# A change to a kernel

A Trainium2 kernel in Tile for eight cores. Each change is traced through the code before it is run; then its result is given, and at the end why.

## The inputs

From the reference program:

~~~python
D_MODEL = 1024
BATCH = 1
SEQ = 2048
DEPTH = 1
D_MIX = 2 * D_MODEL
D_SSD = D_MIX // 2
SSD_HEAD_DIM = 64
SSD_HEADS = D_SSD // SSD_HEAD_DIM
SSD_GROUPS = 2
HEADS_PER_GROUP = SSD_HEADS // SSD_GROUPS
D_STATE = 128
SSD_CONV = 4
CHUNK = 128
D_XBC = D_SSD + 2 * SSD_GROUPS * D_STATE
D_CF = D_MIX - D_SSD
CF_KERNEL = 31
D_FF = 4 * D_MODEL
D_IN_PROJ = D_SSD + D_XBC + SSD_HEADS + 2 * D_CF
EPS = 1e-5
kernel_name = "hymba_style_ssd_conformer_hybrid"
_first_inputs = setup_float32
_narrow_inputs = setup_float32
~~~

The reference program's inputs, by name, type and shape, before any split over the cores:

~~~text
x: bfloat16 [1, 2048, 1024]
c: bfloat16 [1, 1024]
w_ada: bfloat16 [1, 1024, 6144]
b_ada: bfloat16 [1, 6144]
norm_mix_w: bfloat16 [1, 1024]
w_in: bfloat16 [1, 1024, 4624]
conv_ssd_w: bfloat16 [1, 4, 1536]
conv_ssd_b: bfloat16 [1, 1536]
dt_bias: bfloat16 [1, 16]
a_log: bfloat16 [1, 16]
d_skip: bfloat16 [1, 16]
ssd_norm_w: bfloat16 [1, 1024]
conv_cf_w: bfloat16 [1, 31, 1024]
conv_cf_b: bfloat16 [1, 1024]
cf_ln_w: bfloat16 [1, 1024]
cf_ln_b: bfloat16 [1, 1024]
w_out: bfloat16 [1, 2048, 1024]
norm_mlp_w: bfloat16 [1, 1024]
w_mlp1: bfloat16 [1, 1024, 4096]
w_mlp2: bfloat16 [1, 4096, 1024]
norm_final_w: bfloat16 [1024]
~~~

## The kernel

This version passes the check below. Parts that the changes do not touch are left out, as marked.

~~~python
import contextlib
import random
import concourse.bass as bass
import concourse.tile as tile
from concourse import mybir
from concourse.kernels.custom_comms.operand import get_peer_info
from concourse.libnrt import ArmIdentity
F32 = mybir.dt.float32
BF = mybir.dt.bfloat16
AF = mybir.ActivationFunctionType
OP = mybir.AluOpType
AX = mybir.AxisListType
P = 128
D = 1024
KB = 8
T = 256
HALO = 4
UH = 32
UE = T + UH
TE = T + HALO
SEQ = 2048
DFF = 4096
NH = 16
EPS = 1e-5
GROUPS = [list(range(8))]
C_Z, C_XBC, C_DT, C_A, C_B, C_END = 0, 1024, 2560, 2576, 3600, 4624
def input_shard_spec():
    ax = ("core_a", "core_b", "hbm")
    return {
        "w_ada": (None, ax, None),
        "c": (None, ax),
    }
class Arena:
    def __init__(self, pool, limit):
        self.pool, self.limit, self.specs, self.off = pool, limit, {}, {}
    def want(self, name, shape, dtype, t0, t1, at=None):
        n = 1
        for s in shape[1:]:
            n *= s
        size = (n * mybir.dt.size(dtype) + 31) // 32 * 32
        self.specs[name] = (shape, dtype, t0, t1, size, at)
# ... lines 42 to 71 left out
    def __call__(self, name):
        shape, dtype, _, _, _, _ = self.specs[name]
        return self.pool.tile(list(shape), dtype, name=name, tag=name, offset=self.off[name])
def kernel(tc, ins, outs):
# ... lines 76 to 78 left out
    V, S, G, PE, SY = nc.vector, nc.scalar, nc.gpsimd, nc.tensor, nc.sync
    with (
        tc.tile_pool(name="big", bufs=1) as big,
# ... lines 82 to 84 left out
        tc.tile_pool(name="dram", bufs=1, space=bass.MemoryType.DRAM) as dram,
        contextlib.ExitStack() as stack,
    ):
        stack.enter_context(tc.manual_schedule(engines={mybir.EngineType.SP, mybir.EngineType.Pool, mybir.EngineType.DVE,
                                                       mybir.EngineType.Activation, mybir.EngineType.PE}))
        A = Arena(big, 207 * 1024)
        W = A.want
# ... lines 92 to 142 left out
        W("hT", [P, KB, TE], BF, 10, 84)
        W("dtv", [16, T], F32, 12, 24)
        W("la", [16, T], F32, 12, 24)
        W("acs", [16, T], F32, 12, 24)
        W("wst", [16, T], F32, 12, 24)
        W("onesr", [16, T], F32, 0, 24)
        W("acs3", [80, T], BF, 0, 62)
        W("midb", [16, T], BF, 12, 24)
        W("dgd", [16, 16], F32, 12, 24)
        W("acsr", [16, T], F32, 12, 24)
        W("selc", [80, 16], BF, 0, 62)
        W("tokp", [P, 6, 16], F32, 12, 62)
# ... lines 155 to 222 left out
        def ps(pool, shape, dtype=F32):
            tag = {id(pmm): "mm", id(pr): "r", id(pt): "t"}[id(pool)]
            tp_n[0] += 1
            return pool.tile(list(shape), dtype, tag=tag, name=f"{tag}{tp_n[0]}")
        SYNC = mybir.DependencyInfo(mybir.DependencyClass.Sync, mybir.DependencyReason.DATA)
        bulk_q = []
        def bulk(dst, src):
            ins_ = SY.dma_start(out=dst, in_=src)
            if len(bulk_q) >= 3:
                tc.add_manual_dep(ins_.ins, bulk_q[-3].ins.name, SYNC, reason="paced load")
            bulk_q.append(ins_)
            return ins_
        identf = A("identf")
        G.memset(identf[:], 0.0)
        G.affine_select(out=identf[:], in_=identf[:], compare_op=OP.not_equal, fill=1.0,
                        base=0, pattern=[[-1, P]], channel_multiplier=1)
        @contextlib.contextmanager
        def exchange(dst):
            with tc.collective(replica_groups=GROUPS, shared_outs=[dst], sems=1) as cc:
                def send(src, **kw):
                    inc = cc.remote_dma_broadcast_einops(dst, src, remote_sem=cc.sems[0], **kw)
                    cc.wait_inc(cc.sems[0], inc, acquire=[dst])
                yield send
        def mod_partial(wt, nblk):
            pm = ps(pt, [P, nblk])
            for j in range(nblk):
                PE.matmul(pm[:, j:j + 1], lhsT=wt[:, j * P:(j + 1) * P], rhs=cab[:, 0:1], start=True, stop=True)
            return pm
        mr0 = A("mr0")
        first_exchange = contextlib.ExitStack()
        send = first_exchange.enter_context(exchange(mr0[:, 0:8, :]))
        identb = A("identb")
        V.tensor_copy(identb[:], identf[:])
        smallf = A("smallf")
        V.memset(smallf[:, 0:4], 1.0)
        halom = A("halom")
        G.memset(halom[:], 1.0)
        G.memset(halom[:, 0:1], 0.0)
        mhalf = A("mhalf")
        G.memset(mhalf[:], -0.5)
        zero = A("zero")
        G.memset(zero[:], 0.0)
        epsc = A("epsc")
        G.memset(epsc[:], EPS)
        onesb = A("onesb")
        for j, v in enumerate((1.0, 1.0 / 512, 1.0 / D)):
            G.memset(onesb[:, j:j + 1], v)
        onesr = A("onesr")
        G.memset(onesr[:], 1.0)
        acs3 = A("acs3")
        G.memset(acs3[:], 0.0)
        selc = A("selc")
        G.memset(selc[:], 0.0)
        for base in (0, -32, -64):
            G.affine_select(out=selc[:], in_=selc[:], compare_op=OP.not_equal, fill=1.0,
                            base=base, pattern=[[-1, 16]], channel_multiplier=1)
        sel16 = A("sel16")
        V.tensor_reduce(out=sel16[:], in_=identf[:].rearrange("p (r q) -> p q r", q=16), axis=AX.X, op=OP.add)
        trim = A("trim")
        G.memset(trim[:], 1.0)
        G.affine_select(out=trim[:], in_=trim[:], compare_op=OP.is_ge, fill=0.0,
                        base=0, pattern=[[1, P]], channel_multiplier=-1)
        m32 = A("m32")
        G.memset(m32[:], 0.0)
        for base in (0, -32, -64, -96):
            G.affine_select(out=m32[:], in_=m32[:], compare_op=OP.not_equal, fill=0.5,
                            base=base, pattern=[[-1, 32]], channel_multiplier=1)
        ca, cin = A("ca"), A("cin")
        SY.dma_start(out=cin[:], in_=ins["c"].rearrange("o k -> k o"), allow_slow_non_contiguous=True)
        pid_s = nc.sync.partition_id()
        pid_v = nc.vector.partition_id()
        wada0, wada1 = A("wada0"), A("wada1")
        for q in range(2):
            S.dma_start(out=wada0[:, q * 1024:(q + 1) * 1024], in_=ins["w_ada"][0, :, q * 1024:(q + 1) * 1024])
        prow, prowb, prow2 = A("prow"), A("prowb"), A("prow2")
        r0 = 0
        PO = {}
        prm = []
        for nm, cnt in (("b_ada", 48), ("norm_mix_w", 8), ("norm_mlp_w", 8), ("conv_ssd_b", 12),
                        ("ssd_norm_w", 8), ("conv_cf_b", 8), ("cf_ln_w", 8), ("cf_ln_b", 8)):
            prm.append((nm, r0, cnt))
            PO[nm] = r0
            r0 += cnt
        def load_prm(eng, lst):
            for nm, r, cnt in lst:
                dst = prow[r:r + cnt, :] if r < 56 else prowb[r - 56:r - 56 + cnt, :]
                eng.dma_start(out=dst, in_=ins[nm][0, :].rearrange("(b p) -> b p", p=P))
        warm = A("warm")
        V.memset(warm[:], 0.0)
        S.activation(out=warm[:], in_=warm[:], func=AF.Exp)
        S.activation(out=ca[:, 0:1], in_=cin[:], func=AF.Tanh, scale=0.5)
        xt = A("xt")
        xh = A("xh")
        for t in range(2):
            SY.dma_start(out=xt[:, t, :], in_=x[0, bass.ds(pid_s * T + t * P, P), :])
        SY.dma_start(out=xh[:], in_=x[0, bass.ds((pid_s * T + (SEQ - HALO)) % SEQ, HALO), :])
        hml = A("hml")
        V.tensor_copy(hml[:], halom[:, bass.ds(pid_v, 1)])
        ccr = A("ccr")
        V.memset(ccr[0:1, :], 0.0)
        wxbc, wglu, wz = A("wxbc"), A("wglu"), A("wz")
        w3 = w_in[0].rearrange("(kb p) c -> p kb c", p=P)
        SY.dma_start(out=wxbc[:, :, 1536:1552], in_=w3[:, :, C_DT:C_A])
        hd, hdb = A("hd"), A("hdb")
        load_prm(SY, prm[0:2])
        SY.dma_start(out=prow2[:], in_=ins["conv_ssd_w"][0].rearrange("k (b p) -> (k b) p", p=P))
        V.tensor_scalar(out=ca[:, 1:2], in0=ca[:, 0:1], scalar1=0.5, scalar2=0.5, op0=OP.mult, op1=OP.add)
        cab = A("cab")
        V.tensor_tensor(out=cab[:, 0:1], in0=ca[:, 1:2], in1=cin[:], op=OP.mult)
        params = A("params")
        scw = A("scw")
        mod = A("mod")
        def warm_pe(n, cols, pool=pmm):
            pw = ps(pool, [P, 512])
            for _ in range(n):
                PE.matmul(pw[:, 0:cols], lhsT=wada0[:, 0:P], rhs=wada0[:, 0:cols], start=True, stop=True)
        def mod_finish(nblk, mr, lo):
            V.tensor_reduce(out=mod[:, lo:lo + nblk], in_=mr[:].rearrange("p r j -> p j r"), axis=AX.X, op=OP.add)
        mp0 = A("mp0")
        ms_copy = S.copy(mp0[:], mod_partial(wada0, 16)[:])
        warm_pe(3, 512)
        send(mp0[:], repeat="R p f -> S p R f")
        first_exchange.close()
        for j, nm in enumerate(("dt_bias", "a_log")):
            SY.dma_start(out=hdb[:, j:j + 1], in_=ins[nm][0, :].rearrange("(h o) -> h o", o=1),
                         allow_slow_non_contiguous=True)
        load_prm(SY, prm[2:4])
        first = bulk(wxbc[:, :, 1024:1280], w3[:, :, C_XBC + 1024:C_XBC + 1280])
        tc.add_manual_dep(first.ins, ms_copy.ins.name, SYNC, reason="behind the first exchange")
        bulk(wxbc[:, :, 1280:1536], w3[:, :, C_XBC + 1280:C_XBC + 1536])
        load_prm(SY, prm[4:8])
        for q in range(4):
            bulk(wxbc[:, :, q * 256:(q + 1) * 256], w3[:, :, C_XBC + q * 256:C_XBC + (q + 1) * 256])
            if q == 1:
                SY.dma_start(out=ccr[1:32, :], in_=ins["conv_cf_w"][0])
        for q in range(2):
            bulk(wada1[:, q * 2048:(q + 1) * 2048], ins["w_ada"][0, :, 2048 + q * 2048:4096 + q * 2048])
        ud = [dram.tile([n * P, UE], BF, name=f"ud{b}") for b, n in enumerate((4, 2, 2))]
        for u, n in zip(ud, (4, 2, 2)):
            SY.dma_start(out=u[:].rearrange("(i p) n -> p i n", p=P)[:, :, 0:UH], in_=zero[:, 0:n, :])
        dskip, dskipb = A("dskip"), A("dskipb")
        for hh in range(2):
            SY.dma_start(
                out=dskipb[hh * 64:(hh + 1) * 64, :],
                in_=ins["d_skip"][0, :].rearrange("(b h) -> h b", h=2)[hh:hh + 1, :].broadcast_to([64, 8]),
                allow_slow_non_contiguous=True)
        for q in range(4):
            for b, c0 in ((1, C_B), (0, C_A)):
                bulk(wglu[:, :, b * D + q * 256:b * D + (q + 1) * 256], w3[:, :, c0 + q * 256:c0 + (q + 1) * 256])
        for q in range(4):
            bulk(wz[:, :, q * 256:(q + 1) * 256], w3[:, :, q * 256:(q + 1) * 256])
        wo = [A("wo0"), A("wo1")]
        wov = ins["w_out"][0].rearrange("(kb p) c -> p kb c", p=P)
        def load_wo(i):
            for q in range(4):
                bulk(wo[i][:, 2 * q:2 * q + 2, :], wov[:, 8 * i + 2 * q:8 * i + 2 * q + 2, :])
        for q in (1, 0):
            load_wo(q)
        xs, xsh = A("xs"), A("xsh")
        sqj = A("sqj")
        ss = smallf
        def rstd_cols(dst, src, n, p=P):
            V.tensor_scalar(out=dst, in0=src, scalar1=EPS, scalar2=None, op0=OP.add)
            G.tensor_tensor(out=dst, in0=dst, in1=mhalf[0:p, 0:n], op=OP.pow)
        V.scalar_tensor_tensor(out=sqj[:], in0=xt[:, 0, :], scalar=1.0 / D, in1=xt[:, 0, :], op0=OP.mult, op1=OP.mult,
                               accum_out=ss[:, 0:1])
        S.activation(out=xs[:, 1, 0:512], in_=xt[:, 1, 0:512], func=AF.Square, scale=1.0 / 32, accum_out=ss[:, 1:2])
        rstd_cols(ss[:, 4:5], ss[:, 0:1], 1)
        V.scalar_tensor_tensor(out=sqj[:, 512:D], in0=xt[:, 1, 512:D], scalar=1.0 / D, in1=xt[:, 1, 512:D],
                               op0=OP.mult, op1=OP.mult, accum_out=ss[:, 3:4])
        S.activation(out=xsh[:], in_=xh[:], func=AF.Square, scale=1.0 / 32, accum_out=ss[0:HALO, 2:3])
        warm_pe(1, 512)
        pp = ps(pr, [P, 56], BF)
        PE.transpose(pp[:], prow[:], identb[0:56, 0:56])
        V.tensor_copy(params[:, 0:56], pp[:])
        V.tensor_copy(mr0[:, 8, :], pp[:, 0:16])
        pp2 = ps(pr, [P, 48], BF)
        PE.transpose(pp2[:], prow2[:], identb[0:48, 0:48])
        V.scalar_tensor_tensor(out=ss[:, 5:6], in0=ss[:, 1:2], scalar=EPS, in1=ss[:, 3:4], op0=OP.add, op1=OP.add)
        G.tensor_tensor(out=ss[:, 5:6], in0=ss[:, 5:6], in1=mhalf[:, 0:1], op=OP.pow)
        V.tensor_scalar(out=xs[:, 0, :], in0=xt[:, 0, :], scalar1=ss[:, 4:5], scalar2=None, op0=OP.mult)
        V.tensor_scalar(out=ss[0:HALO, 6:7], in0=ss[0:HALO, 2:3], scalar1=EPS, scalar2=None, op0=OP.add)
        G.tensor_tensor(out=ss[0:HALO, 6:7], in0=ss[0:HALO, 6:7], in1=mhalf[0:HALO, 0:1], op=OP.pow)
        G.tensor_tensor(out=ss[0:HALO, 6:7], in0=ss[0:HALO, 6:7], in1=hml[0:HALO, :], op=OP.mult)
        V.tensor_scalar(out=xs[:, 1, :], in0=xt[:, 1, :], scalar1=ss[:, 5:6], scalar2=None, op0=OP.mult)
        warm_pe(10, 128)
        KA, KV = (0, 1, 3, 6), (2, 4, 5, 7)
        pxs = [ps(pmm, [P, 4, T], BF) for _ in range(2)]
        pxh = ps(pr, [P, KB, HALO], BF)
        def x_view(k):
            return pxs[0][:, KA.index(k), :] if k in KA else pxs[1][:, KV.index(k), :]
        def x_cols(k, t):
            cs = slice(k * P, (k + 1) * P)
            if t < 0:
                PE.transpose(pxh[:, k, :], xsh[:, cs], identb[0:HALO, 0:HALO])
            else:
                PE.transpose(x_view(k)[:, t * P:(t + 1) * P], xs[:, t, cs], identb[:])
        for k in range(KB):
            x_cols(k, 0)
        for k in range(KB):
            x_cols(k, 1)
        mod_finish(16, mr0, 0)
        amlp, hm, hhf = A("amlp"), A("hm"), A("hhf")
        V.scalar_tensor_tensor(out=mod[:, 8:16], in0=mod[:, 8:16], scalar=1.0,
                               in1=params[:, PO["norm_mix_w"]:PO["norm_mix_w"] + 8], op0=OP.add, op1=OP.mult)
        V.tensor_scalar(out=hm[:, 0:8], in0=mod[:, 0:8], scalar1=hml[:], scalar2=None, op0=OP.mult)
        hT = A("hT")
        V.tensor_scalar(out=xsh[:], in0=xh[:], scalar1=ss[0:HALO, 6:7], scalar2=None, op0=OP.mult)
        for k in range(KB):
            x_cols(k, -1)
        warm_pe(1, 256, pr)
        def halo_cols():
            for j, (op, by) in enumerate(((OP.mult, mod[:, 8:16]), (OP.add, hm[:, 0:8]))):
                V.tensor_tensor(out=(hT if j else hhf)[:, :, 0:HALO], in0=(hhf if j else pxh)[:],
                                in1=by.unsqueeze(2).broadcast_to([P, KB, HALO]), op=op)
        halo_cols()
        for k in KA:
            S.activation(out=hT[:, k, HALO:TE], in_=x_view(k), func=AF.Identity, scale=mod[:, 8 + k:9 + k],
                         bias=mod[:, k:k + 1])
        V.tensor_copy(scw[:], pp2[:])
        dgx = A("dgx")
        PEM = [8, 9, 10, 11, 0, 2, 4, 6, 7]
        scm = scw[:].rearrange("p (k m) -> p m k", m=12)
        for i, m in enumerate(PEM):
            G.tensor_tensor(out=dgx[:, 4 * i:4 * i + 4, :], in0=identb[:].unsqueeze(1).broadcast_to([P, 4, P]),
                            in1=scm[:, m, :].unsqueeze(2).broadcast_to([P, 4, P]), op=OP.mult)
        for k in KV:
            V.tensor_scalar(out=hT[:, k, HALO:TE], in0=x_view(k), scalar1=mod[:, 8 + k:9 + k], scalar2=mod[:, k:k + 1],
                            op0=OP.mult, op1=OP.add)
        V.tensor_copy(hd[:, 0:2], hdb[:])
        S.activation(out=hd[:, 2:3], in_=hd[:, 1:2], func=AF.Exp)
        pdt = ps(pt, [16, T])
        xorder = [8, 9, 10, 11, 1, 0, 3, 2, 5, 4, 6, 7]
        pa2 = [ps(pmm, [P, 260]) for _ in range(2)]
        for k in range(KB):
            for j in range(2):
                m = xorder[j]
                PE.matmul(pa2[j][:], lhsT=wxbc[:, k, m * P:(m + 1) * P], rhs=hT[:, k, :],
                          start=(k == 0), stop=(k == KB - 1))
        xbT, xbS = A("xbT"), A("xbS")
        cb0 = PO["conv_ssd_b"]
        tokp = A("tokp")
        cva = [A("cva0"), A("cva1")]
        def xbc_proj(m, pa=None):
            if pa is None:
                pa = ps(pmm, [P, 260])
                for k in range(KB):
                    PE.matmul(pa[:], lhsT=wxbc[:, k, m * P:(m + 1) * P], rhs=hT[:, k, :],
                              start=(k == 0), stop=(k == KB - 1))
            if m not in PEM:
                cv = cva[m // 2 % 2]
                V.tensor_scalar(out=cv[:], in0=pa[:, 1:1 + T], scalar1=scw[:, m:m + 1], scalar2=None, op0=OP.mult)
                for k in range(1, 4):
                    V.scalar_tensor_tensor(out=cv[:], in0=pa[:, 1 + k:1 + k + T], scalar=scw[:, k * 12 + m:k * 12 + m + 1],
                                           in1=cv[:], op0=OP.mult, op1=OP.add)
                S.activation(out=xbS[:, m, :], in_=cv[:], func=AF.Silu, bias=params[:, cb0 + m:cb0 + m + 1])
            elif m % 2:
                S.copy(xbT[:, m, :], pa[:])
            else:
                V.tensor_copy(xbT[:, m, :], pa[:])
        for j in range(2):
            xbc_proj(xorder[j], pa2[j])
        for k in range(KB):
            PE.matmul(pdt[:], lhsT=wxbc[:, k, 1536:1552], rhs=hT[:, k, HALO:TE], start=(k == 0), stop=(k == KB - 1))
        dtv, la, acs, wst = (A(n) for n in ("dtv", "la", "acs", "wst"))
        S.activation(out=dtv[:], in_=pdt[:], func=AF.Softplus, bias=hd[:, 0:1])
        V.tensor_scalar(out=la[:], in0=dtv[:], scalar1=hd[:, 2:3], scalar2=-1.0, op0=OP.mult, op1=OP.mult)
        V.tensor_tensor_scan(out=acs[:], data0=onesr[:], data1=la[:], initial=0.0, op0=OP.mult, op1=OP.add)
        acsr, mid = A("acsr"), A("midb")
        Dt, dgd = A("Dt"), A("dgd")
        S.activation(out=wst[:], in_=acs[:], func=AF.Exp, scale=-1.0, bias=acs[:, T - 1:T])
        V.tensor_scalar(out=dgd[:], in0=identf[0:16, 0:16], scalar1=acs[:, T - 1:T], scalar2=None, op0=OP.mult)
        V.tensor_copy(acs3[0:16, :], acs[:])
        V.tensor_tensor(out=acsr[:], in0=acs[:], in1=acs3[0:16, :], op=OP.subtract)
        V.tensor_tensor(out=wst[:], in0=wst[:], in1=dtv[:], op=OP.mult)
        V.tensor_copy(acs3[32:48, :], acsr[:])
        V.tensor_copy(mid[:], acsr[:])
        V.tensor_tensor(out=acs3[64:80, :], in0=acsr[:], in1=mid[:], op=OP.subtract)
        pid_a = nc.scalar.partition_id()
        def xbc_conv(m):
            if m not in PEM:
                return
            pc = ps(pr, [P, T])
            for k in range(4):
                PE.matmul(pc[:], lhsT=dgx[:, PEM.index(m) * 4 + k, :], rhs=xbT[:, m, 1 + k:1 + k + T],
                          start=(k == 0), stop=(k == 3))
            S.activation(out=xbS[:, m, :], in_=pc[:], func=AF.Silu, bias=params[:, cb0 + m:cb0 + m + 1])
        def dt_rows():
            pD = ps(pt, [P, 16])
            PE.matmul(pD[:], lhsT=onesr[:, 0:P], rhs=dgd[:], start=True, stop=True)
            S.activation(out=Dt[:], in_=pD[:], func=AF.Exp)
            ptk = ps(pr, [P, 6, 16])
            for j, src in enumerate((acs, dtv, wst)):
                for t in range(2):
                    PE.transpose(ptk[:, 2 * j + t, :], src[:, t * P:(t + 1) * P], identf[0:16, 0:16])
            V.tensor_scalar(out=tokp[:, 0:2, :], in0=ptk[:, 0:2, :], scalar1=-1.0, scalar2=None, op0=OP.mult)
            V.tensor_copy(tokp[:, 2:6, :], ptk[:, 2:6, :])
        cw = A("cw")
        cwq = cw[:].rearrange("p (b q g) -> p b q g", q=4, g=8)
        def cw_copies():
            pcw = ps(pt, [P, 8, 32], BF)
            for b in range(8):
                PE.transpose(pcw[:, b, :], ccr[:, b * P:(b + 1) * P], identb[0:32, 0:32])
            for s in range(4):
                for q in range(4):
                    src = pcw[32 * q:32 * q + 32].rearrange("p b (g s) -> p b g s", s=4)[:, :, :, s]
                    S.copy(cwq[32 * s:32 * s + 32, :, q, :], src)
        cfw = A("cfw")
        def cfw_build(lo, hi):
            for h in range(lo, hi):
                G.tensor_tensor(out=cfw[:, h * 16:(h + 1) * 16, :],
                                in0=m32[:].unsqueeze(1).broadcast_to([P, 16, 32]),
                                in1=cw[:, h * 16:(h + 1) * 16].unsqueeze(2).broadcast_to([P, 16, 32]), op=OP.mult)
        for n_, m in enumerate(xorder):
            if n_ >= 2:
                xbc_proj(m)
            if n_ == 6:
                cw_copies()
            if n_ == 3:
                dt_rows()
                pp3 = ps(pr, [P, 52], BF)
                PE.transpose(pp3[:], prowb[:], identb[0:52, 0:52])
                V.tensor_copy(params[:, 56:108], pp3[:])
            if n_ >= 4:
                xbc_conv(xorder[n_ - 4])
        mp1, mr1 = A("mp1"), A("mr1")
        with exchange(mr1[:, 0:8, :]) as send:
            cfw_build(0, 8)
            V.tensor_copy(mp1[:], mod_partial(wada1, 32)[:])
            V.tensor_copy(mr1[:, 8, :], params[:, 16:48])
            send(mp1[:], repeat="R p f -> S p R f")
        for m in xorder[8:]:
            xbc_conv(m)
        V.tensor_copy(dskip[:], dskipb[:])
        cbm = A("cbm")
        btok = A("btok")
        pbt = ps(pt, [P, 4, P], BF)
        for g in range(2):
            for t in range(2):
                PE.transpose(pbt[:, 2 * g + t, :], xbS[:, 8 + g, t * P:(t + 1) * P], identb[:])
        V.tensor_copy(btok[:].rearrange("p g t n -> p (g t) n"), pbt[:])
        xdt, xw = A("xdt"), A("xw")
        pay, rcv = A("pay"), A("rcv")
        V.tensor_copy(pay[:, :, P:P + 4].bitcast(F32), Dt[:].rearrange("p (b h) -> p b h", h=2))
        pxts = []
        for t in range(2):
            pxt = ps(pmm, [P, D], BF)
            for b in range(8):
                PE.transpose(pxt[:, b * P:(b + 1) * P], xbS[:, b, t * P:(t + 1) * P], identb[:])
            pxts.append(pxt)
        def xscaled(dst, t, j):
            V.tensor_tensor(out=dst[:, t, :].rearrange("p (h d) -> p h d", d=64),
                            in0=pxts[t][:].rearrange("p (h d) -> p h d", d=64),
                            in1=tokp[:, j + t, :].unsqueeze(2).broadcast_to([P, 16, 64]), op=OP.mult)
        for t in range(2):
            xscaled(xw, t, 4)
        E, EA = A("E"), A("EA")
        segs = [A("seg0"), A("seg1")]
        y1 = A("y1")
        def e_rows(hp):
            pR = ps(pr, [P, 2, T])
            for j in range(2):
                h = 2 * hp + j
                PE.matmul(pR[:, j, :], lhsT=selc[:, h:h + 1].broadcast_to([80, P]), rhs=acs3[:], start=True, stop=True)
            sg = segs[hp % 2]
            for j in range(2):
                h = 2 * hp + j
                for t in range(2):
                    V.tensor_scalar(out=sg[:, j, t, :], in0=pR[:, j, t * P:(t + 1) * P],
                                    scalar1=tokp[:, t, h:h + 1], scalar2=0.0, op0=OP.add, op1=OP.min)
            return pR
        def e_exps(hp, pR):
            S.activation(out=EA[:, 2 * hp:2 * hp + 2, :], in_=pR[:], func=AF.Exp)
            for j in range(2):
                h = 2 * hp + j
                S.activation(out=E[:, h, P:T], in_=pR[:, j, P:T], func=AF.Exp, bias=tokp[:, 0, h:h + 1])
            S.activation(out=E[:, 2 * hp:2 * hp + 2, :].rearrange("p h (b l) -> p h b l", l=P)[:, :, 0:3:2, :],
                         in_=segs[hp % 2][:], func=AF.Exp)
        def y_weights(hp):
            g = hp // 4
            V.tensor_tensor(out=E[:, 2 * hp:2 * hp + 2, :], in0=E[:, 2 * hp:2 * hp + 2, :],
                            in1=cbm[:, g:g + 1, :].broadcast_to([P, 2, 384]), op=OP.mult)
        def y_diag(hp):
            py = ps(pt, [P, T])
            for j in range(2):
                h = 2 * hp + j
                rows = slice(64 * j, 64 * j + 64)
                PE.matmul(py[rows, :], lhsT=xdt[:, 0, h * 64:(h + 1) * 64], rhs=E[:, h, 0:T],
                          start=True, stop=False)
                PE.matmul(py[rows, P:T], lhsT=xdt[:, 1, h * 64:(h + 1) * 64], rhs=E[:, h, T:384],
                          start=False, stop=True)
            V.scalar_tensor_tensor(out=y1[:, hp, :], in0=xbS[:, hp, :], scalar=dskip[:, hp:hp + 1],
                                   in1=py[:], op0=OP.mult, op1=OP.add)
        uT = A("uT")
        ths = [A("th0"), A("th1")]
        U4 = A("U4")
        w1 = {}
        w1v = ins["w_mlp1"][0].rearrange("(kb p) c -> p kb c", p=P)
        def load_w1(idx):
            for i in idx:
                w1[i] = A(f"w1_{i}")
                for h in range(2):
                    bulk(w1[i][:, 4 * h:4 * h + 4, :], w1v[:, 4 * h:4 * h + 4, i * 512:(i + 1) * 512])
        def u4_write(b, lo, hi):
            SY.dma_start(out=ud[b][:].rearrange("(i p) n -> p i n", p=P)[:, :, UH:UE], in_=uT[:, lo:hi, :])
            for arm in tc.SwitchCoreId([mybir.EngineType.Pool], n=512):
                chip = [ArmIdentity(k, n=512) for k in range(arm - arm % 8, arm - arm % 8 + 8)]
                by_rank = {a.logical % 8: a for a in chip}
                rank = arm.logical % 8
                if rank < 7:
                    to = get_peer_info(arm.pa, by_rank[rank + 1].pa)
                    hc.remote_dma_fused([bass.RemoteDMATransfer(
                        dma_engine_mask=to.peer_dma_mask,
                        pieces=[([bass.Src(uT[:, i, T - UH:T])],
                                 [bass.Dst(ud[b][(i - lo) * P:(i - lo + 1) * P, 0:UH], rid=to.peer_routing_id,
                                           pnc=to.peer_pid, write_sem=hc.sems[b].sem)]) for i in range(lo, hi)])])
                if rank:
                    hc.wait_inc(hc.sems[b], get_peer_info(by_rank[rank - 1].pa, arm.pa).peer_dma_mask.bit_count(),
                                acquire=[ud[b][:, 0:UH]])
        def u4_load(b, lo, hi):
            src = ud[b][:].rearrange("(g c) n -> c g n", c=32)
            for s in range(4):
                SY.dma_start(out=U4[32 * s:32 * s + 32, 4 * lo:4 * hi, :], in_=src[:, :, s + 1:s + 285])
        def ssd_scan():
            pre, hs = A("pre"), A("hs")
            G.memset(pre[:, 0, :], 0.0)
            dec = rcv[:, :, P:P + 4].bitcast(F32)
            G.tensor_copy(hs[:, 1, :], rcv[:, 0, 0:P])
            for j in range(1, 7):
                nxt = hs[:, j + 1, :]
                G.tensor_tensor(out=nxt.rearrange("p (h c) -> p h c", h=2), in0=hs[:, j, :].rearrange("p (h c) -> p h c", h=2),
                                in1=dec[:, j, :].unsqueeze(2).broadcast_to([P, 2, 64]), op=OP.mult)
                G.tensor_tensor(out=nxt, in0=nxt, in1=rcv[:, j, 0:P], op=OP.add)
            G.tensor_copy(pre[:, 1:8, :], hs[:, 1:8, :])
            inc = hc.remote_dma_broadcast_einops(hin[:], pre[:], remote_sem=hc.sems[3], rearrange="R p S f -> S p R f")
            hc.wait_inc(hc.sems[3], inc, acquire=[hin[:]])
        def glu_mm(i):
            pa = ps(pmm, [P, T])
            pb = ps(pmm, [P, T])
            for k in range(KB):
                PE.matmul(pb[:], lhsT=wglu[:, k, D + i * P:D + (i + 1) * P], rhs=hT[:, k, HALO:TE],
                          start=(k == 0), stop=(k == KB - 1))
            for k in range(KB):
                PE.matmul(pa[:], lhsT=wglu[:, k, i * P:(i + 1) * P], rhs=hT[:, k, HALO:TE],
                          start=(k == 0), stop=(k == KB - 1))
            return pa, pb
        for t in range(2):
            xscaled(xdt, t, 2)
        gmb = A("gmb")
        pR = e_rows(0)
        pab = glu_mm(0)
        with exchange(rcv[:]) as send:
            cfw_build(8, 10)
            for g in range(2):
                pS = ps(pr if g else pt, [P, 512])
                for t in range(2):
                    PE.matmul(pS[:], lhsT=btok[:, g, t, :], rhs=xw[:, t, g * 512:(g + 1) * 512],
                              start=(t == 0), stop=(t == 1))
                S.copy(pay[:, 4 * g:4 * g + 4, 0:P], pS[:].rearrange("p (b c) -> p b c", c=P))
            send(pay[:], rearrange="R p S f -> S p R f")
        cfw_build(10, 16)
        for g in range(2):
            pcb = ps(pt, [P, 384])
            Bt, Ct = xbS[:, 8 + g, :], xbS[:, 10 + g, :]
            PE.matmul(pcb[:, 0:T], lhsT=Bt[:, 0:P], rhs=Ct[:], start=True, stop=True)
            PE.matmul(pcb[:, T:384], lhsT=Bt[:, P:T], rhs=Ct[:, P:T], start=True, stop=True)
            V.tensor_tensor(out=cbm[:, g, 0:P], in0=pcb[:, 0:P], in1=trim[:], op=OP.mult)
            V.tensor_copy(cbm[:, g, P:T], pcb[:, P:T])
            V.tensor_tensor(out=cbm[:, g, T:384], in0=pcb[:, T:384], in1=trim[:], op=OP.mult)
        e_exps(0, pR)
        hin = A("hin")
        halo = contextlib.ExitStack()
        hc = halo.enter_context(tc.collective(replica_groups=GROUPS, shared_outs=[hin[:], *(u[:] for u in ud)], sems=4))
        for i in range(8):
            if i:
                pab = glu_mm(i)
            pa, pb = pab
            th = ths[i % 2]
            S.activation(out=th[:], in_=pb[:], func=AF.Tanh, scale=0.5)
            if i < 7:
                pR = e_rows(i + 1)
            V.scalar_tensor_tensor(out=uT[:, i, :], in0=th[:], scalar=1.0, in1=pa[:], op0=OP.add, op1=OP.mult)
            if i < 7:
                e_exps(i + 1, pR)
            if i == 3:
                u4_write(0, 0, 4)
            if i == 5:
                u4_write(1, 4, 6)
                u4_load(0, 0, 4)
            if i == 7:
                u4_write(2, 6, 8)
                u4_load(1, 4, 6)
                u4_load(2, 6, 8)
                halo.close()
                load_w1(range(0, 3))
            y_weights(i)
            if i == 2:
                ssd_scan()
            if i == 1:
                mod_finish(32, mr1, 16)
                V.scalar_tensor_tensor(out=amlp[:], in0=mod[:, 32:40], scalar=1.0,
                                       in1=params[:, PO["norm_mlp_w"]:PO["norm_mlp_w"] + 8], op0=OP.add, op1=OP.mult)
                V.tensor_copy(gmb[:], mod[:])
            if i >= 2:
                y_diag(i - 2)
        for hp in range(8):
            g = hp // 4
            G.tensor_tensor(out=EA[:, 2 * hp:2 * hp + 2, :], in0=EA[:, 2 * hp:2 * hp + 2, :],
                            in1=xbS[:, 10 + g:11 + g, :].broadcast_to([P, 2, T]), op=OP.mult)
        load_w1(range(3, 7))
        gmix, gmlp, wf = A("gmix"), A("gmlp"), A("wf")
        def gate_row(j):
            dst, col = ((gmix, 16), (gmlp, 40))[j // 2]
            half = j % 2
            pg = ps(pr, [P, 512])
            for b in range(4):
                bb = half * 4 + b
                PE.matmul(pg[:, b * P:(b + 1) * P],
                          lhsT=gmb[:, col + bb:col + bb + 1].broadcast_to([P, P]), rhs=identb[:],
                          start=True, stop=True)
            S.copy(dst[:, half * 512:(half + 1) * 512], pg[:])
        sz, uu = A("sz"), A("uu")
        ccb = PO["conv_cf_b"]
        def z_block(i):
            pz = ps(pmm, [P, T])
            for k in range(KB):
                PE.matmul(pz[:], lhsT=wz[:, k, i * P:(i + 1) * P], rhs=hT[:, k, HALO:TE],
                          start=(k == 0), stop=(k == KB - 1))
            S.activation(out=sz[:, i, :], in_=pz[:], func=AF.Silu)
        def cf_block(i):
            pc = ps(pmm, [P, T])
            for g in range(8):
                for q in range(4):
                    PE.matmul(pc[32 * q:32 * q + 32, :], lhsT=cfw[:, (i * 4 + q) * 8 + g, :],
                              rhs=U4[:, i * 4 + q, 4 * g:4 * g + T], start=(g == 0), stop=(g == 7))
            S.activation(out=uu[:, i, 0, :], in_=pc[:], func=AF.Identity, bias=params[:, ccb + i:ccb + i + 1])
            V.tensor_tensor(out=uu[:, i, 1, :], in0=uu[:, i, 0, :], in1=uu[:, i, 0, :], op=OP.mult)
        yg, ysq, rstdy, yo = A("yg"), A("ysq"), A("rstdy"), A("yo")
        sn = PO["ssd_norm_w"]
        yc, ycb, ucb = A("ycol"), A("ycb"), A("ucb")
        def y_off(hp):
            py = ps(pr, [P, T])
            for j in range(2):
                h = 2 * hp + j
                PE.matmul(py[64 * j:64 * j + 64, :], lhsT=hin[:, hp, 64 * j:64 * j + 64], rhs=EA[:, h, :],
                          start=True, stop=True)
            V.tensor_tensor(out=y1[:, hp, :], in0=y1[:, hp, :], in1=py[:], op=OP.add)
            G.tensor_tensor(out=yg[:, hp, :], in0=y1[:, hp, :], in1=sz[:, hp, :], op=OP.mult)
        def y_square(hp):
            V.tensor_tensor(out=ysq[:, hp:hp + 4, :], in0=yg[:, hp:hp + 4, :], in1=yg[:, hp:hp + 4, :], op=OP.mult)
        def y_stats(g):
            pyc = ps(pt, [P, 2])
            for t in range(2):
                for i in range(4):
                    PE.matmul(pyc[:, t:t + 1], lhsT=ysq[:, 4 * g + i, t * P:(t + 1) * P],
                              rhs=onesb[:, 1:2], start=(i == 0), stop=(i == 3))
            c0 = 4 * g
            V.tensor_scalar(out=yc[:, c0:c0 + 2], in0=pyc[:], scalar1=EPS, scalar2=None, op0=OP.add)
            G.tensor_tensor(out=ycb[:, 2 * g:2 * g + 2], in0=yc[:, c0:c0 + 2], in1=mhalf[:, 0:2], op=OP.pow)
        def y_out(g):
            c0 = 4 * g
            pyb = ps(pt, [P, T])
            for t in range(2):
                PE.matmul(pyb[:, t * P:(t + 1) * P], lhsT=ycb[:, 2 * g + t:2 * g + t + 1].broadcast_to([P, P]),
                          rhs=identb[:], start=True, stop=True)
            S.copy(rstdy[:, g, :], pyb[:])
            for i in range(4 * g, 4 * g + 4):
                V.scalar_tensor_tensor(out=yo[:, i, :], in0=yg[:, i, :], scalar=params[:, sn + i:sn + i + 1],
                                       in1=rstdy[:, g, :], op0=OP.mult, op1=OP.mult)
        uc = A("ucol")
        mean, rstdu = A("mean"), A("rstdu")
        ut, uo = A("ut"), A("uo")
        lw, lb = PO["cf_ln_w"], PO["cf_ln_b"]
        def u_stats():
            pst = ps(pt, [P, 4])
            for t in range(2):
                for j in range(2):
                    for i in range(8):
                        PE.matmul(pst[:, 2 * j + t:2 * j + t + 1], lhsT=uu[:, i, j, t * P:(t + 1) * P],
                                  rhs=onesb[:, 2:3], start=(i == 0), stop=(i == 7))
            V.tensor_copy(uc[:, 0:4], pst[:])
            V.tensor_tensor(out=uc[:, 4:6], in0=uc[:, 0:2], in1=uc[:, 0:2], op=OP.mult)
            V.tensor_tensor(out=uc[:, 6:8], in0=uc[:, 2:4], in1=uc[:, 4:6], op=OP.subtract)
            V.tensor_scalar(out=uc[:, 6:8], in0=uc[:, 6:8], scalar1=0.0, scalar2=EPS, op0=OP.max, op1=OP.add)
            V.tensor_copy(ucb[:, 0:2], uc[:, 0:2])
            G.tensor_tensor(out=ucb[:, 2:4], in0=uc[:, 6:8], in1=mhalf[:, 0:2], op=OP.pow)
        def u_rows():
            pbc = ps(pt, [P, 2, T])
            for j in range(2):
                for t in range(2):
                    c0 = 2 * j + t
                    PE.matmul(pbc[:, j, t * P:(t + 1) * P], lhsT=ucb[:, c0:c0 + 1].broadcast_to([P, P]), rhs=identb[:],
                              start=True, stop=True)
            V.tensor_copy(mean[:], pbc[:, 0, :])
            S.copy(rstdu[:], pbc[:, 1, :])
        def u_out(i):
            V.tensor_tensor(out=ut[:, i:i + 2, :], in0=uu[:, i:i + 2, 0, :],
                            in1=mean[:].unsqueeze(1).broadcast_to([P, 2, T]), op=OP.subtract)
            V.tensor_tensor(out=ut[:, i:i + 2, :], in0=ut[:, i:i + 2, :],
                            in1=rstdu[:].unsqueeze(1).broadcast_to([P, 2, T]), op=OP.mult)
            for j in (i, i + 1):
                S.activation(out=uo[:, j, :], in_=ut[:, j, :], func=AF.Silu, scale=params[:, lw + j:lw + j + 1],
                             bias=params[:, lb + j:lb + j + 1])
        for j in range(4):
            gate_row(j)
        y_diag(6)
        z_block(0)
        y_diag(7)
        for i in range(8):
            cf_block(i)
        SY.dma_start(out=wf[:], in_=ins["norm_final_w"].rearrange("(o d) -> o d", o=1).broadcast_to([P, D]))
        y_off(0)
        z_block(1)
        u_stats()
        y_off(1)
        z_block(2)
        y_off(2)
        u_rows()
        xr = A("xr")
        for i in range(3, 7):
            u_out(2 * i - 6)
            z_block(i)
            y_off(i)
            if i == 4:
                for t in range(2):
                    S.dma_start(out=xr[:, t, :], in_=x[0, bass.ds(pid_a * T + t * P, P), :])
            if i == 5:
                y_square(0)
        z_block(7)
        S.preload_act_table(AF.Sqrt)
        y_stats(0)
        y_off(7)
        load_w1(range(7, 8))
        acc = {}
        for t in range(2):
            for n in range(2):
                acc[t, n] = ps(pmm, [P, 512])
        def wout(t, n, half, lo=0, hi=8):
            src = uo if half else yo
            for kb in range(lo, hi):
                PE.matmul(acc[t, n][:], lhsT=src[:, kb, t * P:(t + 1) * P],
                          rhs=wo[half][:, kb, n * 512:(n + 1) * 512], start=(half == 1 and kb == 0),
                          stop=(half == 0 and kb == 7))
# ... lines 866 to 879 left out
        def load_w2(idx):
            for i in idx:
                w2[i] = A(f"w2_{i}")
                for h in range(2):
                    bulk(w2[i][:, 2 * h:2 * h + 2, :], w2v[:, i * 4 + 2 * h:i * 4 + 2 * h + 2, :])
# ... lines 885 to 887 left out
        FS = 12
        def mlp1(f, ts):
            pf = ps(pmm, [P, ts.stop - ts.start])
            for k in range(KB):
                PE.matmul(pf[:], lhsT=w1[f // 4][:, k, (f % 4) * P:(f % 4 + 1) * P], rhs=h2T[:, k, ts],
                          start=(k == 0), stop=(k == KB - 1))
            S.activation(out=hr[:, f % 4, ts], in_=pf[:], func=AF.Relu)
            V.tensor_tensor(out=hff[:, f, ts], in0=hr[:, f % 4, ts], in1=hr[:, f % 4, ts], op=OP.mult)
        def x2_add(t, n):
            cs = slice(n * 512, (n + 1) * 512)
            V.tensor_tensor(out=x2[:, t, cs], in0=acc[t, n][:], in1=gmix[:, cs], op=OP.mult)
            V.tensor_tensor(out=x2[:, t, cs], in0=x2[:, t, cs], in1=xr[:, t, cs], op=OP.add)
        def x2_sq(t, n):
            cs = slice(n * 512, (n + 1) * 512)
            S.activation(out=sqj2[:, cs], in_=x2[:, t, cs], func=AF.Square, scale=1.0 / 32,
                         accum_out=ss[:, 24 + 2 * t + n:25 + 2 * t + n])
        def x2_norm(t):
            V.tensor_tensor(out=ss[:, 8 + t:9 + t], in0=ss[:, 24 + 2 * t:25 + 2 * t], in1=ss[:, 25 + 2 * t:26 + 2 * t], op=OP.add)
            S.activation(out=ss[:, 10 + t:11 + t], in_=ss[:, 8 + t:9 + t], func=AF.Sqrt, bias=epsc[:, 0:1])
            V.reciprocal(out=ss[:, 10 + t:11 + t], in_=ss[:, 10 + t:11 + t])
            V.tensor_scalar(out=xs2[:, t, :], in0=x2[:, t, :], scalar1=ss[:, 10 + t:11 + t], scalar2=None, op0=OP.mult)
# ... lines 909 to 963 left out
        def gate_w2(eng, k):
            wk = w2[k // 4][:, k % 4, :]
            eng.tensor_tensor(out=wk, in0=wk, in1=gmlp[:], op=OP.mult)
# ... lines 967 to 969 left out
        G.tensor_copy(x2hl[:, 0, :], x2b[2][:])
        G.tensor_tensor(out=x2hl[:, 1, :], in0=x2b[2][:], in1=x2hl[:, 0, :], op=OP.subtract)
        for f in range(FS, 32):
            mlp1(f, slice(0, T))
# ... lines 974 to 995 left out
        def mm_half(n):
            a2 = ps(pmm, [P, 512])
            cs = slice(n * 512, (n + 1) * 512)
            for k in range(32):
                PE.matmul(a2[:], lhsT=hff[:, k, 0:P], rhs=w2[k // 4][:, k % 4, cs],
                          start=(k == 0), stop=(k == 31))
            return a2
        def add_half(n, a2):
            cs = slice(n * 512, (n + 1) * 512)
            V.tensor_tensor(out=mo[:, cs], in0=a2[:], in1=x2[:, 0, cs], op=OP.add)
            S.activation(out=sqj2[:, cs], in_=mo[:, cs], func=AF.Square, scale=1.0 / 32, accum_out=ss[:, 16 + n:17 + n])
        def mm_part(u, k0, k1, a3):
            t0, nt, nq = pieces[u]
            nc_ = D // nq
            if u == 2 and k0 == 0:
                for i in range(2):
                    PE.matmul(a3[:], lhsT=identb[:], rhs=x2hl[:, i, :], start=(i == 0), stop=False)
            for k in range(k0, k1):
                for q in range(nq):
                    PE.matmul(a3[nt * q:nt * q + nt, :], lhsT=hff[:, k, P + t0:P + t0 + nt],
                              rhs=w2[k // 4][:, k % 4, nc_ * q:nc_ * q + nc_], start=(k == 0 and u < 2), stop=(k == 31))
        def add_part(u, a3):
            nq = pieces[u][2]
            src = a3
            if u < 2:
                src = mo1[u]
                V.tensor_tensor(out=src[:], in0=a3[:], in1=x2b[u][:], op=OP.add)
            S.activation(out=sqj2[:, 0:D // nq], in_=src[:], func=AF.Square, scale=1.0 / 32,
                         accum_out=ss[:, 32 + u:33 + u])
            return src
        def sum_part(u, src):
            nq = pieces[u][2]
            pq = ps(pt, [P, 1])
            PE.matmul(pq[:], lhsT=swp[nq][:], rhs=ss[:, 32 + u:33 + u], start=True, stop=True)
            S.activation(out=ss[:, 36 + u:37 + u], in_=pq[:], func=AF.Sqrt, bias=epsc[:, 0:1])
            V.reciprocal(out=ss[:, 36 + u:37 + u], in_=ss[:, 36 + u:37 + u])
            V.scalar_tensor_tensor(out=ob1[u][:], in0=src[:], scalar=ss[:, 36 + u:37 + u], in1=wfq[nq][:],
                                   op0=OP.mult, op1=OP.mult)
        ov = out[0].rearrange("(r t p) d -> t p r d", t=2, p=P)
        def store_p():
            SY.dma_start(out=ov[0, :, 0, :], in_=ob[:])
            for r0, r1 in ((0, 4), (4, 7)):
                SY.dma_start(out=ov[0, :, r0 + 1:r1 + 1, :], in_=oall0[:, r0:r1, :])
        def part_slots(u, r):
            _, nt, nq = pieces[u]
            nc_ = D // nq
            return [(ob1[u][nt * q:nt * q + nt, :], oal1[u][:, r, nc_ * q:nc_ * q + nc_]) for q in range(nq)]
        def store_part(u):
            t0, nt, nq = pieces[u]
            od = out[0].rearrange("(r t p) d -> t p r d", t=2, p=P)[1, t0:t0 + nt]
            def own(q):
                (S if u == 2 else SY).dma_start(out=od[:, 0, D // nq * q:D // nq * (q + 1)], in_=ob1[u][nt * q:nt * q + nt, :])
            for q in range(nq - (u == 1)):
                own(q)
            SY.dma_start(out=od[:, 1:8, :], in_=oal1[u][:])
            if u == 1:
                own(nq - 1)
        SP, ACT = mybir.EngineType.SP, mybir.EngineType.Activation
# ... lines 1054 to 1057 left out
        V.tensor_tensor(out=ss[:, 21:22], in0=ss[:, 16:17], in1=ss[:, 17:18], op=OP.add)
        S.activation(out=ss[:, 22:23], in_=ss[:, 21:22], func=AF.Sqrt, bias=epsc[:, 0:1])
        V.reciprocal(out=ss[:, 22:23], in_=ss[:, 22:23])
        V.scalar_tensor_tensor(out=ob[:], in0=mo[:], scalar=ss[:, 22:23], in1=wf[:], op0=OP.mult, op1=OP.mult)
# ... lines 1062 to 1073 left out
~~~

## The check

Each version is built for the chip and then run in the instruction-level simulator with its race detector on. The run must end, and the outputs must be finite and agree with the reference within bounds. A version can fail by a data race, a semaphore race, a deadlock, NaN or inf, wrong values, a read of memory that it has not written, or a refusal by the build. The simulator fills memory that was never written with NaN and refuses most reads of bytes that still belong to an earlier tile. Tile gives a tile its slot at its first write; tiles of one tag take their slots in the order in which the code first writes them, while other ready work may be reordered; a deadlock over slots is found when the kernel is built.

## Change 1, to the kernel above

~~~diff
--- before.py
+++ after.py
@@ -492,12 +492,6 @@
         Dt, dgd = A("Dt"), A("dgd")
         S.activation(out=wst[:], in_=acs[:], func=AF.Exp, scale=-1.0, bias=acs[:, T - 1:T])
         V.tensor_scalar(out=dgd[:], in0=identf[0:16, 0:16], scalar1=acs[:, T - 1:T], scalar2=None, op0=OP.mult)
-        V.tensor_copy(acs3[0:16, :], acs[:])
-        V.tensor_tensor(out=acsr[:], in0=acs[:], in1=acs3[0:16, :], op=OP.subtract)
-        V.tensor_tensor(out=wst[:], in0=wst[:], in1=dtv[:], op=OP.mult)
-        V.tensor_copy(acs3[32:48, :], acsr[:])
-        V.tensor_copy(mid[:], acsr[:])
-        V.tensor_tensor(out=acs3[64:80, :], in0=acsr[:], in1=mid[:], op=OP.subtract)
         pid_a = nc.scalar.partition_id()
         def xbc_conv(m):
             if m not in PEM:
@@ -507,6 +501,14 @@
                 PE.matmul(pc[:], lhsT=dgx[:, PEM.index(m) * 4 + k, :], rhs=xbT[:, m, 1 + k:1 + k + T],
                           start=(k == 0), stop=(k == 3))
             S.activation(out=xbS[:, m, :], in_=pc[:], func=AF.Silu, bias=params[:, cb0 + m:cb0 + m + 1])
+        for m in xorder[2:4]:
+            xbc_proj(m)
+        V.tensor_copy(acs3[0:16, :], acs[:])
+        V.tensor_tensor(out=acsr[:], in0=acs[:], in1=acs3[0:16, :], op=OP.subtract)
+        V.tensor_tensor(out=wst[:], in0=wst[:], in1=dtv[:], op=OP.mult)
+        V.tensor_copy(acs3[32:48, :], acsr[:])
+        V.tensor_copy(mid[:], acsr[:])
+        V.tensor_tensor(out=acs3[64:80, :], in0=acsr[:], in1=mid[:], op=OP.subtract)
         def dt_rows():
             pD = ps(pt, [P, 16])
             PE.matmul(pD[:], lhsT=onesr[:, 0:P], rhs=dgd[:], start=True, stop=True)
@@ -534,11 +536,11 @@
                                 in0=m32[:].unsqueeze(1).broadcast_to([P, 16, 32]),
                                 in1=cw[:, h * 16:(h + 1) * 16].unsqueeze(2).broadcast_to([P, 16, 32]), op=OP.mult)
         for n_, m in enumerate(xorder):
-            if n_ >= 2:
+            if n_ >= 4:
                 xbc_proj(m)
-            if n_ == 6:
+            if n_ == 7:
                 cw_copies()
-            if n_ == 3:
+            if n_ == 5:
                 dt_rows()
                 pp3 = ps(pr, [P, 52], BF)
                 PE.transpose(pp3[:], prowb[:], identb[0:52, 0:52])
~~~

### Trace

1. The diff, in order.
 - Hunk 1 removes six Vector instructions after `dgd`. They write `acs3` (three 16-row bands), `acsr`, `wst` and `mid`.
 - Hunk 2 adds `for m in xorder[2:4]: xbc_proj(m)` (blocks 10 and 11, PSUM tag "mm", buffer `xbT`) and puts the six instructions back after it.
 - Hunk 3 changes three loop tests: projection from `n_ >= 2` to `n_ >= 4`, `cw_copies()` from 6 to 7 (tag "t", buffer `cw`), and `dt_rows()` with the `pp3` transpose and copy from 3 to 5 (tags "t" and "r", buffers `Dt`, `tokp`, `params[:, 56:108]`).

2. Hunk 1 and the moved chain. Does any reader of the six results come between the old and new places? Beside `pid_a = nc.scalar.partition_id()`, the instructions now in between are those of `xbc_proj(10)` and `xbc_proj(11)`. They read `wxbc` and `hT`, and write `xbT[:, 10, :]` by `V.tensor_copy` (even) and `xbT[:, 11, :]` by `S.copy` (odd). None touches `acs3`, `acsr`, `wst` or `mid`. The `Exp` into `wst` still precedes `wst * dtv`, and the subtract into `acsr` still follows the copy into `acs3[0:16, :]`. The first readers, the `wst` transpose in `dt_rows` and `rhs=acs3[:]` in `e_rows`, come later. Operands are unchanged, so legality is unchanged. This closes.

3. Are the projections issued once each? Blocks 8 and 9 come from `pa2`, 10 and 11 from the new loop, and 1, 0, 3, 2, 5, 4, 6, 7 from `n_` = 4 to 11. Twelve blocks, each once, and the "mm" order (8, 9, 10, 11, 1, ...) is the old one. `xbc_proj` is defined above the new loop. This closes.

4. `cw_copies()` at `n_ == 7`: does a reader of `cw` come earlier? The first is `cfw_build(0, 8)`, after the loop. `pcw` still follows `pD` on tag "t", and each has its evacuation issued straight behind it. The pool depths are in left-out lines, but the order offers no new cycle. This closes.

5. `dt_rows()` at `n_ == 5`: do readers of `Dt` and `tokp` come earlier? `Dt` is first read by the copy into `pay`, and `tokp` by `xscaled(xw, t, 4)`, both after the loop. On tag "r", `ptk` and `pp3` now follow the `pc` of `xbc_conv(8)` instead of preceding it; that `pc` is read by a Silu issued at once. Slots close.

6. The `pp3` copy moved with it: `V.tensor_copy(params[:, 56:108], pp3[:])`. Who reads those columns? The parameter list gives `b_ada` 0..47, `norm_mix_w` 48..55, `norm_mlp_w` 56..63, `conv_ssd_b` 64..75. So `cb0 = PO["conv_ssd_b"]` is 64, inside the moved copy. The only earlier printed write is `V.tensor_copy(params[:, 0:56], pp[:])`, which stops at column 55.

7. Running the loop by hand.
 - `n_` = 0 to 3: no projection, no `dt_rows`, no convolution.
 - `n_` = 4, `m` = 1: `xbc_proj(1)`. PEM is [8, 9, 10, 11, 0, 2, 4, 6, 7], so 1 is outside it. The branch runs four Vector steps into `cva[0]`, then `S.activation(out=xbS[:, 1, :], ..., func=AF.Silu, bias=params[:, cb0 + m:cb0 + m + 1])`. That bias is column 65. In the same trip `xbc_conv(xorder[0])`, block 8, reads bias column 72.
 - `n_` = 5: `dt_rows()`, then the `pp3` copy writes columns 56 to 107.
 - `n_` = 11: `xbc_conv(2)` reads column 66, written by then.
 Formerly the copy stood at `n_ == 3`, ahead of both reads.

8. Could scheduling or a dependency repair this? The write comes after the reads in the traced code, so the edge drawn is write-after-read: the copy is held behind the activations. `manual_schedule` lists Activation and DVE as well. The order is therefore certain and not a race. The two Silus take biases from bytes of `params` that no instruction has written under that name. The Trainium skill's ScalarE page states `out = func(scale * in + bias)`, so an unwritten bias enters every element of `xbS[:, 1, :]` and `xbS[:, 8, :]`.

9. The loads cannot fill the gap: `load_prm` fills `prow` and `prowb`, not `params`. The left-out lines before the pools hold arena declarations; the printed lines write 56 to 107 only in the `pp3` copy.

10. Forecast: the moved chain, slots and `cw` hold. The certain fault is the read of `params` columns 65 and 72 at `n_` = 4, one trip before their write at `n_` = 5. It is met on every schedule, at the first Silu of block 1. The read of never-written bytes comes first; NaN in `xbS` would be its consequence.

Verdict before the run: it reads memory that it has not written, or goes out of bounds (chance of passing: 3 in 100).

### Result

The version read memory that it had not written, or went out of bounds.

~~~text
concourse.bass_interp.WorkerFailure: Worker process crashed during simulation: 1 (exit code 1), 2 (exit code 1), 3 (exit code 1), 4 (exit code 1), 5 (exit code 1), 6 (exit code 1), 7 (exit code 1), 8 (exit code 1)
Worker 1 raised RuntimeError: Attempt to read data for sbuf tensor params_209 (id: 39) accessed memory that's uninitialized
(The other workers' errors are in this exception's `raised`, and on stderr.)
~~~

## Trying a fix

Steps 7, 8 and 10 found this fault: the message's `params_209` is `params`, whose column 65 is read at `n_ == 4`, before the `pp3` copy at `n_ == 5`. The copy must precede that trip's projection, so it returns alone to `n_ == 3`; `dt_rows()` stays moved.

~~~diff
--- before.py
+++ after.py
@@ -543,4 +543,5 @@
             if n_ == 5:
                 dt_rows()
+            if n_ == 3:
                 pp3 = ps(pr, [P, 52], BF)
                 PE.transpose(pp3[:], prowb[:], identb[0:52, 0:52])
~~~

Columns 56 to 107 are now written at `n_ == 3`, before the bias reads of columns 65 and 72 at `n_ == 4`. On tag "r" `pp3` precedes `pc` and is copied out at once. The remaining risk is in the arena: `dt_rows()` still reads `acs`, `dtv` and `wst` after first writes of `cva0` and `xbS`, whose places are in left-out lines. The declared end of 24 for those rows makes an overlap unlikely. Chance of passing: 88 in 100.

The patched version passed the check.

The pass confirms that with `pp3` back at `n_ == 3` every bias read is served, and that the delayed `dt_rows()` meets no overlap in the arena; the patched version was not run on a chip. The patch cures the fault and gives up only the delay of the `pp3` transpose and copy. The forecast's "unlikely" rested on left-out lines, since the starts of `cva0` and `xbS` are not printed. No other printed place needs mending.

## Why change 1 failed

The deciding rule comes from Tile: a dependency follows the order in which the code accesses a tile, so a write traced after a read waits behind that read and cannot supply it. Before the change, the copy stood one trip ahead of the first use, so each bias read waited for it.

The fault would be real on a chip too (not run): ScalarE computes `func(scale * in + bias)`, so leftover SBUF bytes would enter `xbS[:, 1, :]` and `xbS[:, 8, :]`.

The trace in hindsight. The forecast was right. Steps 6 and 7 decided it: the column sum and the trip by hand both hold when recounted, as do `xorder`, `PEM` and the twelve projections. Step 4 left the pool depths to left-out lines, and step 9 assigned contents to left-out lines, "hold arena declarations", which is a guess and puts them in the wrong place, since `W = A.want` stands only after the pools are opened; the message settles that no unseen write filled the columns that were read. The patched version keeps the moved `acs3` chain, `dt_rows()` at `n_ == 5` and `cw_copies()` at `n_ == 7`, and its pass agrees with steps 2, 4 and 5 in the simulator, except that `pp3` is again ahead of the `pc` of block 8.

To carry over. When a block is moved later, check every instruction that moves with it, and compare the first read of each part of its output with the new place of the write, by loop trip and by order within the trip.
